# A change to a kernel

A Trainium2 kernel in raw Bass. Each change is traced through the code before it is run; then its result is given, and at the end why.

## The inputs

From the reference program:

~~~python
D_MODEL = 1024
BATCH = 1
SEQ = 512
DEPTH = 1
DEC_BATCH = 8
DEC_SEQ = 4
PAST_LEN = 2048
PAGE_SIZE = 128
N_HEADS = 8
N_KV_HEADS = 2
HEAD_DIM = 64
GQA_GROUP = N_HEADS // N_KV_HEADS
D_ATTN = N_HEADS * HEAD_DIM
D_CONV = D_MODEL - D_ATTN
D_MIX = D_ATTN + D_CONV
D_KV = N_KV_HEADS * HEAD_DIM
D_IN = D_ATTN + 2 * D_KV + 3 * D_CONV
CONV_WIDTH = 3
WINDOW = 128
BLOCK = 128
N_META = 16
N_BUCKETS = 32
MAX_DISTANCE = 128
D_FF = 2816
DN_ALPHA = (2 * DEPTH) ** 0.25
DN_BETA = (8 * DEPTH) ** -0.25
LN_EPS = 1e-5
kernel_name = "hymba_swa_shortconv_macaron_deepnorm_step"
_drawn_inputs = setup_inputs
def setup_inputs(seed: int = 0) -> dict:
    key = jax.random.key(seed)
    ks = jax.random.split(key, 16)
    nrm = lambda k, shape: jax.random.normal(k, shape, jnp.float32)
    x_prompt = nrm(ks[0], (BATCH, SEQ, D_MODEL))
    x_sample = nrm(ks[1], (DEC_BATCH, DEC_SEQ, D_MODEL))
    cache_k = nrm(ks[2], (DEPTH, DEC_BATCH, WINDOW, N_KV_HEADS, HEAD_DIM))
    cache_v = nrm(ks[3], (DEPTH, DEC_BATCH, WINDOW, N_KV_HEADS, HEAD_DIM)) * DN_BETA
    state_conv = nrm(ks[4], (DEPTH, DEC_BATCH, CONV_WIDTH - 1, D_CONV)) * DN_BETA
    meta_tokens = nrm(ks[5], (N_META, D_MODEL))
    rel_bias = 0.5 * nrm(ks[6], (N_BUCKETS, N_HEADS))
    col_scale = jnp.concatenate([
        jnp.ones((D_ATTN + D_KV,), jnp.float32),
        jnp.full((D_KV,), DN_BETA, jnp.float32),
        jnp.ones((2 * D_CONV,), jnp.float32),
        jnp.full((D_CONV,), DN_BETA, jnp.float32)])
    w_in = nrm(ks[7], (DEPTH, D_MODEL, D_IN)) * (D_MODEL ** -0.5) * col_scale
    conv_w = nrm(ks[8], (DEPTH, CONV_WIDTH, D_CONV)) * (CONV_WIDTH ** -0.5)
    attn_sink = nrm(ks[9], (DEPTH, N_HEADS))
    w_out = nrm(ks[10], (DEPTH, D_MIX, D_MODEL)) * (D_MIX ** -0.5) * DN_BETA
    ffn_w_gate = nrm(ks[11], (DEPTH, 2, D_MODEL, D_FF)) * (D_MODEL ** -0.5)
    ffn_w_up = nrm(ks[12], (DEPTH, 2, D_MODEL, D_FF)) * (D_MODEL ** -0.5) * DN_BETA
    ffn_w_down = nrm(ks[13], (DEPTH, 2, D_FF, D_MODEL)) * (D_FF ** -0.5) * DN_BETA
    ln_g = 1.0 + 0.02 * nrm(ks[14], (DEPTH, 3, D_MODEL))
    ln_b = 0.02 * nrm(ks[15], (DEPTH, 3, D_MODEL))
    return {"x_prompt": x_prompt, "x_sample": x_sample, "cache_k": cache_k,
            "cache_v": cache_v, "state_conv": state_conv, "meta_tokens": meta_tokens,
            "rel_bias": rel_bias, "w_in": w_in, "conv_w": conv_w, "attn_sink": attn_sink,
            "w_out": w_out, "ffn_w_gate": ffn_w_gate, "ffn_w_up": ffn_w_up,
            "ffn_w_down": ffn_w_down, "ln_g": ln_g, "ln_b": ln_b}
def setup_inputs(seed=0):
    import zlib
    import numpy as np
    out = dict(_drawn_inputs(seed))
    spreads = {}
    factors = {'meta_tokens': 3.589, 'rel_bias': 3.87, 'attn_sink': 8.0}
    for name, (base, spread) in spreads.items():
        noise = np.random.default_rng([zlib.crc32(name.encode()), seed]).standard_normal(out[name].shape)
        drawn = base * np.exp(spread * noise) if base else spread * noise
        out[name] = __import__('jax').numpy.asarray(drawn.astype(out[name].dtype))
    for name, factor in factors.items():
        out[name] = (out[name] * factor).astype(out[name].dtype)
    return out
~~~

## The kernel

This version passes the check below. Parts that the changes do not touch are left out, as marked.

~~~python
from contextlib import ExitStack
import numpy as np
import concourse.bass as bass
from concourse import mybir
from concourse.alu_op_type import AluOpType as ALU
ACT = mybir.ActivationFunctionType
F32 = mybir.dt.float32
F32R = mybir.dt.float32r
AX_X = mybir.AxisListType.X
P = 128
D_MODEL = 1024
SEQ = 512
N_META = 16
DEC_BATCH = 8
DEC_SEQ = 4
N_HEADS = 8
# ... lines 17 to 22 left out
WINDOW = 128
# ... lines 24 to 30 left out
PROMPT = N_META + SEQ
SAMPLE = DEC_BATCH * DEC_SEQ
TOK = PROMPT + SAMPLE
HALF = TOK // 2
KT = D_MODEL // P
FT = D_FF // P
CT = D_CONV // P
XT = 112
N_XT = TOK // XT
LAST_KEYS = PROMPT - WINDOW
QT = KT // 2
SLOTS = 4
RING = 6
RAWS = 8
N_PAIRS = FT // 2 - 1
# ... lines 46 to 68 left out
UNITS = plan_units()
# ... lines 70 to 74 left out
def pair_unit(f, j):
    return UNITS.index(("st", f, j, 0))
# ... lines 77 to 83 left out
QMAX = 124
SPAN = QMAX + WINDOW
S_COLS = WINDOW + SAMPLE
T_W = WINDOW - 1 + SPAN + 1
# ... lines 88 to 146 left out
FREE, DONE, T_WI = plan_steps()
T_WO = T_WI + 2 * len(WI_ORDER)
T_GU = (0, T_WO + 2 * KT)
def plan_slots():
    ring, last, slot, before = list(range(RING)), {}, [], []
# ... lines 152 to 160 left out
        last[at] = n
# ... lines 162 to 168 left out
def plan_loads():
# ... lines 170 to 176 left out
    last, total, at, before, arrived = {}, [0] * RAWS, {}, {}, {}
    for i, (n, b) in enumerate(keys):
# ... lines 179 to 185 left out
        before[n, b] = last.get(r)
        last[r] = (n, b)
# ... lines 188 to 191 left out
LOADS, RAW, LOAD_BEFORE, ARRIVED = plan_loads()
# ... lines 193 to 211 left out
    return R_FREE + RESIDUALS.index(key) + 1
def r_count(L, c):
    return r_at("wo", L - 2 + c // KT, c % KT) if L in (2, 3) else r_at(L // 4, 1, c, L % 2)
# ... lines 215 to 221 stand in the diff
    valid = (d >= 0) & (d <= WINDOW)
    exact = N_BUCKETS // 2
    df = np.maximum(d, 1).astype(np.float32)
# ... lines 225 to 228 left out
    mask = np.broadcast_to(np.where(valid, 0.0, MASKED).astype(np.float32), (N_HEADS, T_W))
    return one_hot, np.ascontiguousarray(mask)
def build(nc, x_prompt, x_sample, cache_k, cache_v, state_conv, meta_tokens, rel_bias, w_in, conv_w,
# ... lines 232 to 235 left out
    with ctx:
# ... lines 237 to 240 left out
        x_res = sb("x_res", [P, KT, TOK])
# ... lines 242 to 249 left out
        coef = sb("coef", [P, 64])
        sinks = sb("sinks", [P, N_HEADS])
        sink_row = sb("sink_row", [P, 1])
        eps = sb("eps", [P, 1])
        ln_sum = sb("ln_sum", [P, 2, HALF])
# ... lines 255 to 267 left out
        more_raw = sb("more_raw", [P, RAWS - SLOTS, KT * P], F32, ffn_h)
# ... lines 269 to 281 left out
        bias_row = sb("bias_row", [N_HEADS, T_W], F32, early)
# ... lines 283 to 324 left out
        bias = sb("bias", [P, N_HEADS, SPAN], F32, late)
# ... lines 326 to 332 left out
        bias_dram = nc.dram_tensor("bias_dram", (N_HEADS, QMAX, T_W), F32, kind="Internal").ap()
        weights_in = [sem(f"weights_in{i}") for i in range(RAWS)]
        x_in = [sem(f"x_in{i}") for i in range(N_XT)]
        consts_in = sem("consts_in")
        bias_out = sem("bias_out")
# ... lines 338 to 343 left out
        lo_ready = sem("lo_ready")
        lo_pool = sem("lo_pool")
        steps_done = sem("steps_done")
        memset_done = sem("memset_done")
        params_t = sem("params_t")
        coef_ready = sem("coef_ready")
        table_ready = sem("table_ready")
# ... lines 351 to 357 left out
        blocks_summed = sem("blocks_summed")
        p1_copied = sem("p1_copied")
# ... lines 360 to 373 left out
        x_ready = sem("x_ready")
        res_biased = sem("res_biased")
# ... lines 376 to 379 left out
        r_done = sem("r_done")
        sum_done = sem("sum_done")
# ... lines 382 to 386 left out
        var_done = sem("var_done")
# ... lines 388 to 434 left out
        def ln_cols(L):
            return cols(L % 2, L >= 2)
        def ln_width(L):
            return width(L % 2, L >= 2)
        G0, B0, C0 = 0, 24, 48
# ... lines 440 to 454 left out
        h0_sb, h1_sb, c22_sb = (silu_g, h_f32), ln_sum, ln_sq
# ... lines 456 to 484 left out
        LN_PIECES = {3: range(0, 2), 4: range(2, 4), 5: range(4, 8)}
        WO_PIECES = {10: range(0, 2), 11: range(2, 4), 12: range(4, 6), 13: range(6, 8)}
        POOL_LO = tuple(range(4))
# ... lines 488 to 494 stand in the diff
        def rows_count(t, part):
            return 3 * t + part + 1 if t < 3 else 9 + 3 * part + t - 3 + 1
        def y_units(half, pool):
# ... lines 498 to 502 left out
        def squares_of(L, c):
            n = ln_width(L)
            return (ln_sq[:, c % 2, 0:n] if c < 4 else silu_g[:, c - 4, 0:n] if c < 6 else h_f32[:, c - 6, 0:n])
        def copy_v_tiles(act, part):
            act.wait_ge(vt_done, part + 1)
            for i, (slot, src, t0, w) in enumerate(V_TILES[part]):
                last = nc.scalar.activation(v_tok[0:w, slot, :], aux[2 + i // 4][0:w, (i % 4) * P:(i % 4 + 1) * P], ACT.Copy)
            last.then_inc(vt_copied, 1)
# ... lines 511 to 522 left out
        def _(sp):
# ... lines 524 to 529 left out
            def gate_up(f, u):
# ... lines 531 to 533 left out
                sp.dma_start(raw(key, KT), w[:, :, (u // 2) * P:(u // 2 + 1) * P]).then_inc(weights_in[RAW[key]], 16)
            def pair(f, j):
                for b in ("11", "12", "21", "22"):
                    key = (pair_unit(f, j), b)
                    w = (w_gate if b[0] == "1" else w_up)[0, f].rearrange("(k p) n -> p k n", p=P)
                    k0, n0 = (0 if b[1] == "1" else QT), (2 + 2 * j) * P
                    raw_free(key)
                    sp.dma_start(raw(key, QT), w[:, k0:k0 + QT, n0:n0 + 2 * P]).then_inc(weights_in[RAW[key]], 16)
            def down(n):
# ... lines 543 to 546 left out
                sp.dma_start(raw((n, ""), QT)[:, 0:k1 - k0, :],
                             w[:, k0:k1, 2 * P * cp:2 * P * (cp + 1)]).then_inc(weights_in[RAW[n, ""]], 16)
            def load_constants():
                for dst, src in ((hot, one_hot), (bias_row, mask_row), (rel_tab, rel_bias),
# ... lines 551 to 554 left out
                    sp.dma_start(dst if isinstance(dst, bass.AP) else dst[:, :], src).then_inc(consts_in, 16)
                for b in range(4):
                    sp.dma_start(sink_row[32 * b:32 * b + 32, :],
                                  bass.AP(tensor=attn_sink.tensor, offset=0,
                                          ap=[[1, N_HEADS], [0, DEC_SEQ], [1, 1]])).then_inc(consts_in, 16)
            def load_tokens(part):
                for t in X_PARTS[part]:
                    first, end = max(t * XT - N_META, 0), min((t + 1) * XT - N_META, SEQ)
                    at = N_META if t == 0 else 0
                    sp.dma_start(x_rows[at:at + end - first, t, :], x_prompt[0, first:end, :]).then_inc(x_in[t], 16)
                    if t == 0:
                        sp.dma_start(x_rows[0:N_META, 0, :], meta_tokens).then_inc(x_in[t], 16)
# ... lines 567 to 569 left out
            def feed_forward(f):
# ... lines 571 to 587 left out
                for n in down_units(f, 1):
                    if f == 1 and n == down_units(f, 1)[KU * (1 + 3)]:
                        sp.wait_ge(steps_done, FREE[down_units(f, 1)[0]])
# ... lines 591 to 596 left out
            for n, (kind, c) in enumerate(WI_ORDER):
# ... lines 598 to 600 left out
                if kind == "q":
                    for g in range(N_KV):
                        at = (GQA * g + c) * HEAD_DIM
                        sp.dma_start(raw((n, ""), KT)[:, :, g * HEAD_DIM:(g + 1) * HEAD_DIM],
                                     w_in_k[:, :, at:at + HEAD_DIM]).then_inc(weights_in[r], 16)
                else:
                    at = COL0[kind] + c * P
                    sp.dma_start(raw((n, ""), KT), w_in_k[:, :, at:at + P]).then_inc(weights_in[r], 16)
                if n == U_WI + 7:
                    sp.wait_ge(steps_done, T_WI)
                    sp.dma_start(kc_rows[:, :, :], cache_k[0].rearrange("b s g e -> s b (g e)")).then_inc(kc_in, 16)
                    sp.dma_start(st_rows[:, :], state_conv[0].rearrange("b j n -> (b j) n")).then_inc(kc_in, 16)
                    sp.wait_ge(bias_out, 16)
                    sp.dma_start(bias[0:QMAX, :, :],
                                 bass.AP(tensor=bias_dram.tensor, offset=WINDOW - 1,
                                         ap=[[T_W - 1, QMAX], [QMAX * T_W, N_HEADS], [1, SPAN]])).then_inc(bias_in, 16)
# ... lines 617 to 658 left out
            for half in range(2):
                d, g = y_units(half, False), y_units(half, True)
                for t, b in d[:2] + g[:1] + d[2:] + g[1:]:
# ... lines 662 to 665 left out
                    first, end = max(t0, N_META), min(t0 + w, PROMPT)
# ... lines 667 to 675 left out
        def _(pe):
# ... lines 677 to 764 left out
            def pair_step(f, j, s):
                n, q, off = pair_unit(f, j) + s, N_PAIRS * f + j, N_META * f
# ... lines 767 to 849 left out
            def down_both(f, chunk, cp):
                n0 = UNITS.index(("dn", f, chunk, cp, 0, None))
# ... lines 852 to 870 left out
            def down_half(f, cp, half):
                n0 = UNITS.index(("dn", f, 1, cp, 0, half))
# ... lines 873 to 1042 left out
            pe.wait_ge(x_ready, 3 * KT)
# ... lines 1044 to 1057 left out
            for k in range(WO_STEPS):
# ... lines 1059 to 1063 left out
                if k >= 3 and k != 11:
                    pe.wait_ge(r_done, r_count(2, wo_before(k)))
# ... lines 1066 to 1075 left out
                products(acc[wo_bank(k)], n, range(2, KT), *mix, t0=2).then_inc(steps_done, 1)
# ... lines 1077 to 1090 left out
        def _(act):
            def weight_hi(n):
                k = tiles_of(n) * P
                act.wait_ge(weights_in[RAW[n, ""]], ARRIVED[n, ""])
                if BEFORE[n] is not None:
                    act.wait_ge(steps_done, FREE[BEFORE[n]])
                nc.scalar.activation(split_hi(n, 1)[:, 0, 0:k], raw((n, ""), 1)[:, 0, 0:k], ACT.Copy).then_inc(hi_ready, 1)
            def block_hi(f, j, s):
                n0 = pair_unit(f, j)
                n = n0 + s
                src = split_sum(n) if s == 2 else raw((n0, ("11", "12", None, "21", "11", "12", "22")[s]), 1)
                if s in (0, 1, 6):
# ... lines 1103 to 1109 stand in the diff
            def next_hi(n):
                if n is None:
                    return
                if UNITS[n][0] == "st":
# ... lines 1114 to 1116 left out
            def silu(f, half, ab, first=False):
                m = 4 * f + 2 * half + ab
                act.wait_ge(steps_done, DONE["gu", f, 2 * ab, half])
                if m >= 2 or not first:
                    act.wait_ge(h_done, m - 1)
                nc.scalar.activation(silu_g[:, ab, 0:width(half, f)], acc[2 * ab][:, 0:width(half, f)], ACT.Silu).then_inc(silu_done, 1)
            def hidden_hi(f, half, ab):
                m = 4 * f + 2 * half + ab
                act.wait_ge(h_done, m + 1)
                nc.scalar.activation(h_hi[:, ab, cols(half, f)], h_f32[:, ab, 0:width(half, f)], ACT.Copy).then_inc(h_hi_done, 1)
            def combination_hi(f, i):
                act.wait_ge(combined, 4 * f + i + 1)
                if i < 3:
                    dst = t_hi[:, i, :, :]
                else:
                    act.wait_ge(steps_done, FREE[U_GU[f] + 3])
                    dst = x_hi[:, 0:QT, HALF:TOK]
                nc.scalar.activation(dst, t_raw[:, i, :, :], ACT.Copy).then_inc(combo_hi, 1)
            def gate_up_first(f, ahead=0):
                n = U_GU[f] + 4
                if ahead < 1:
                    silu(f, 0, 0, first=f == 0)
                hidden_hi(f, 0, 0)
                if ahead < 2:
                    silu(f, 0, 1, first=f == 0)
# ... lines 1142 to 1184 stand in the diff
                elif s == 6:
                    act.wait_ge(h0_done, q + 1)
                    nc.scalar.activation(h_hi[:, pair_tiles(j), off:HALF], h0[:, :, off:HALF], ACT.Copy).then_inc(h0_hi_done, 1)
                next_hi(following(n))
                if s == 1:
                    act.wait_ge(c11_done, q + 1)
                    nc.scalar.activation(h0[:, :, off:HALF], h0[:, :, off:HALF], ACT.Silu).then_inc(silu_h0, 1)
                elif s == 5:
                    act.wait_ge(h1_done, q + 1)
                    nc.scalar.activation(h_hi[:, pair_tiles(j), HALF:TOK], h1_sb[:, :, :], ACT.Copy).then_inc(h1_hi_done, 1)
            def ln_square(L, chunks=range(KT)):
                for c in chunks:
# ... lines 1197 to 1199 left out
                    nc.scalar.activation(squares_of(L, c), x_res[:, c, ln_cols(L)], ACT.Square).then_inc(squared, 1)
            def sqrt_table(L):
                nc.scalar.activation(warm[:, L:L + 1], eps[:, :], ACT.Sqrt)
            def ln_std(L):
                act.wait_ge(var_done, L + 1)
                if L >= 1:
                    act.wait_ge(scaled, KT * L)
                nc.scalar.activation(rstd[:, 0:ln_width(L)], aux[1][:, 0:ln_width(L)], ACT.Sqrt, bias=eps[:, :]).then_inc(std_done, 1)
            def ln_hi(L, chunks):
                for c in chunks:
                    act.wait_ge(scaled, 8 * L + c + 1)
# ... lines 1211 to 1216 stand in the diff
                nc.scalar.activation(row_std[0:w, t:t + 1], row_mv[0:w, t, 1:2], ACT.Sqrt, bias=eps[0:w, :]
                                     ).then_inc(row_std_done, 1)
            def rows_norm(t, b):
                w = Y_TILES[t][2]
                act.wait_ge(row_shift_done, t + 1)
                act.wait_ge(rows_t, rows_count(t, b))
                nc.scalar.activation(y_rows[0:w, t, 512 * b:512 * b + 512], y_bank(t, b)[0:w, :], ACT.Identity,
                                     scale=row_rstd[0:w, t:t + 1], bias=row_shift[0:w, t:t + 1]).then_inc(rows_normed, 1)
            def down(f):
                units = down_units(f, 1)
                for i, n in enumerate(units):
# ... lines 1228 to 1231 left out
                    if f == 0 and e == 3:
                        ln_std(0)
                    if f == 0 and e in LN_PIECES:
                        ln_hi(0, LN_PIECES[e][:2])
# ... lines 1236 to 1241 stand in the diff
                    if f == 1 and e == 5:
                        rows_norm(*y_units(0, True)[0])
                        rows_norm(*y_units(0, True)[1])
            def feed_forward(f):
                if f == 1:
# ... lines 1247 to 1249 left out
                    silu(f, 0, 0)
                    ln_hi(3, range(0, 4))
                    silu(f, 0, 1)
# ... lines 1253 to 1261 stand in the diff
                    for s in range(7):
                        pair_step(f, j, s)
                for n in down_units(f, 0):
                    next_hi(following(n))
                for j in range(A_PAIRS, N_PAIRS):
                    for s in range(7):
                        pair_step(f, j, s)
                down(f)
            act.dma_start(ident[:, :], identity).then_inc(ident_in, 16)
            def token_copy(part, c):
                cs = x_cols(part)
                act.wait_ge(xt_done, KT * part + c + 1)
                nc.scalar.activation(x_res[:, c, cs], x_bank(part, c)[:, 0:cs.stop - cs.start], ACT.Copy).then_inc(x0_act, 1)
            def token_hi(part, c):
                cs = x_cols(part)
                act.wait_ge((x0_dve, x0_act)[c % 2], (KT * part + c) // 2 + 1)
                nc.scalar.activation(x_hi[:, c, cs], x_res[:, c, cs], ACT.Copy).then_inc(x_hi_done, 1)
# ... lines 1279 to 1297 left out
            def evacuate(m):
                u, half = WI_STEPS[m]
                kind, c = WI_ORDER[u]
                act.wait_ge(steps_done, T_WI + m + 1)
# ... lines 1302 to 1308 left out
                nc.scalar.activation(dst, src, ACT.Copy).then_inc(z_act, 1)
# ... lines 1310 to 1316 left out
            def copy_probs(a):
# ... lines 1318 to 1321 left out
                if b == "s":
                    nc.scalar.activation(p_t[:, 0, 0:P], aux[2][:, 0:P], ACT.Copy).then_inc(pt_copied, 1)
                    nc.scalar.activation(p_t[0:SAMPLE, 1, 0:P], aux[3][0:SAMPLE, 0:P], ACT.Copy).then_inc(pt_copied, 1)
# ... lines 1325 to 1328 left out
                nc.scalar.activation(p_t[0:la, 0, 0:GQA * nq], src[0:la, 0:GQA * nq], ACT.Copy).then_inc(pt_copied, 1)
                nc.scalar.activation(p_t[0:nq, 1, 0:GQA * nq], aux[3][0:nq, 0:GQA * nq], ACT.Copy).then_inc(pt_copied, 1)
# ... lines 1331 to 1344 left out
            def exps(a):
# ... lines 1346 to 1348 left out
                for h in range(heads):
                    nc.scalar.activation(probs[0:rows, a % 3, h, 0:span], probs[0:rows, a % 3, h, 0:span], ACT.Exp,
                                         bias=neg_max[0:rows, a % 3, h:h + 1], accum_out=row_sum[0:rows, a % 3, h:h + 1])
                for h in range(heads):
                    sk = sink_row[:, :] if b == "s" else sinks[0:rows, 4 * g + h:4 * g + h + 1]
                    e = nc.scalar.activation(sink_exp[0:rows, a % 3, h:h + 1], sk, ACT.Exp,
                                             bias=neg_max[0:rows, a % 3, h:h + 1])
                e.then_inc(exps_done, 1)
            def attention(k, odd):
# ... lines 1358 to 1362 left out
                elif 1 <= k < len(ITEMS) + 1:
                    exps(k - 1)
            def split_after(step):
                for n in range(U_WI + SLOTS, U_GU[1] + SLOTS):
                    if FREE[BEFORE[n]] == step + 1:
# ... lines 1368 to 1379 left out
            for m in range(4, len(WI_STEPS)):
                kind = WI_ORDER[WI_STEPS[m][0]][0]
                if m >= AB and (m - AB) % 2 == 0:
                    attention((m - AB) // 2, odd=False)
                if kind == "bg":
# ... lines 1385 to 1390 stand in the diff
                    for i in range(2):
                        nc.scalar.activation(kc_t[:, 4 * i:4 * i + 4, :],
                                             aux[i][:, :].rearrange("p (b s) -> p b s", b=4), ACT.Copy)
                    nc.scalar.activation(u_s[:, :, :, 0:2], aux[2][:, 0:64].rearrange("p (c b j) -> p c b j", c=CT, b=DEC_BATCH),
                                         ACT.Copy).then_inc(kct_copied, 1)
# ... lines 1396 to 1401 left out
            for k in range(WO_STEPS):
# ... lines 1403 to 1413 left out
                if k == 6:
                    act.wait_ge(ut_done, 1)
                    for j in range(2):
                        nc.scalar.activation(u_rows[:, j, :], aux[2 + j][0:DEC_BATCH, :], ACT.Copy).then_inc(ut_copied, 1)
# ... lines 1418 to 1423 stand in the diff
            rows_norm(*y_units(1, True)[0])
            rows_std(5)
            rows_norm(*y_units(1, True)[1])
        @block.vector
        def _(dve):
# ... lines 1429 to 1435 left out
            def block_sum(f, j, i):
                n0, q = pair_unit(f, j), N_PAIRS * f + j
                a11, a12, a21, a22 = [raw((n0, b), 1) for b in ("11", "12", "21", "22")]
                s2 = split_sum(n0 + 2)
                if i == 0:
                    dve.wait_ge(weights_in[RAW[n0, "21"]], ARRIVED[n0, "21"])
                    out, a, b, op = a11, a11, a21, ALU.subtract
                elif i == 1:
                    dve.wait_ge(weights_in[RAW[n0, "22"]], ARRIVED[n0, "22"])
                    out, a, b, op = a21, a21, a22, ALU.add
                elif i == 2:
                    dve.wait_ge(blocks_summed, 4 * q + 1)
                    if BEFORE[n0 + 2] is not None:
# ... lines 1449 to 1455 stand in the diff
                n0 = pair_unit(f, j)
                n = n0 + s
                src = split_sum(n) if s == 2 else raw((n0, ("11", "12", None, "21", "11", "12", "22")[s]), 1)
                dve.wait_ge(hi_ready, n + 1)
                nc.vector.tensor_tensor(split_lo(n, 1), src, split_hi(n, 1).bitcast(F32), ALU.subtract).then_inc(lo_ready, 1)
            def next_lo(n):
# ... lines 1462 to 1467 left out
                if s == 2:
                    block_sum(f, j, 2)
                    block_sum(f, j, 3)
# ... lines 1471 to 1476 stand in the diff
                dve.wait_ge(silu_done, m + 1)
                dve.wait_ge(steps_done, DONE["gu", f, 2 * ab + 1, half])
                if m >= 2 or not first:
                    dve.wait_ge(h_hi_done, m - 1)
                    dve.wait_ge(h_ready, m - 1)
                w = width(half, f)
                nc.vector.scalar_tensor_tensor(h_f32[:, ab, 0:w], silu_g[:, ab, 0:w], 0.5, acc[2 * ab + 1][:, 0:w],
                                               ALU.mult, ALU.mult).then_inc(h_done, 1)
# ... lines 1485 to 1489 left out
            def combination(f, i):
                b11, b12 = x_res[:, 0:QT, 0:HALF], x_res[:, 0:QT, HALF:TOK]
                b21, b22 = x_res[:, QT:KT, 0:HALF], x_res[:, QT:KT, HALF:TOK]
                if f and i == 0:
                    dve.wait_ge(res_biased, 4 * KT)
# ... lines 1495 to 1503 left out
            def gate_up_first(f, ahead=0):
                n = U_GU[f] + 4
                if ahead < 1:
                    hidden(f, 0, 0, first=f == 0)
                hidden_lo(f, 0, 0)
                if ahead < 2:
# ... lines 1510 to 1519 stand in the diff
                next_lo(n + 2)
                hidden_lo(f, 1, 0)
                combination_lo(f, 0)
                next_lo(n + 3)
                hidden(f, 1, 1)
# ... lines 1525 to 1531 left out
            def pair_step(f, j, s):
                n, q, off = pair_unit(f, j) + s, N_PAIRS * f + j, N_META * f
                x, y, z = pair_banks(j)
                h0, tiles = h0_sb[q % 2], pair_tiles(j)
                if s == 1:
                    dve.wait_ge(steps_done, FREE[n])
                    dve.wait_ge(p1_copied, q + 1)
                    nc.vector.tensor_tensor(h0[:, :, off:HALF], h0[:, :, off:HALF], z[:, :, off:HALF], ALU.add
                                            ).then_inc(c11_done, 1)
                elif s == 4:
                    dve.wait_ge(steps_done, FREE[n])
                    dve.wait_ge(p5_copied, q + 1)
                    nc.vector.tensor_tensor(c22_sb[:, :, :], c22_sb[:, :, :], x, ALU.add).then_inc(c22_done, 1)
                elif s == 5:
                    dve.wait_ge(steps_done, FREE[n])
                    dve.wait_ge(u2_copied, q + 1)
                    nc.vector.tensor_tensor(h1_sb[:, :, :], h1_sb[:, :, :], y, ALU.add).then_inc(c12_done, 1)
                elif s == 6:
                    dve.wait_ge(steps_done, FREE[n])
                    dve.wait_ge(silu_h0, q + 1)
                    nc.vector.scalar_tensor_tensor(h0[:, :, off:HALF], h0[:, :, off:HALF], 0.5, x[:, :, off:HALF],
                                                   ALU.mult, ALU.mult).then_inc(h0_done, 1)
                next_lo(following(n))
                if s == 5:
                    dve.wait_ge(silu_h1, q + 1)
                    dve.wait_ge(c22_done, q + 1)
                    nc.vector.scalar_tensor_tensor(h1_sb[:, :, :], h1_sb[:, :, :], 0.5, c22_sb[:, :, :],
                                                   ALU.mult, ALU.mult).then_inc(h1_done, 1)
                elif s == 6:
                    dve.wait_ge(h1_hi_done, q + 1)
                    nc.vector.tensor_tensor(h_lo[:, tiles, HALF:TOK], h1_sb[:, :, :],
                                            h_hi[:, tiles, HALF:TOK].bitcast(F32), ALU.subtract).then_inc(h1_ready, 1)
                    dve.wait_ge(h0_hi_done, q + 1)
                    nc.vector.tensor_tensor(h_lo[:, tiles, off:HALF], h0[:, :, off:HALF],
                                            h_hi[:, tiles, off:HALF].bitcast(F32), ALU.subtract).then_inc(h0_ready, 1)
            def residual_first(f, c, half):
                dve.wait_ge(steps_done, DONE[f, 0, c, half])
                x = x_res[:, c, cols(half, f)]
                nc.vector.scalar_tensor_tensor(x, x, ALPHA, banks[:, down_bank(0, c, half), 0:width(half, f)],
                                               ALU.mult, ALU.add).then_inc(r_done, 1)
            def residual(L, c, bank, step, first=False, last=False):
                half = L % 2
                dve.wait_ge(steps_done, step)
                x = x_res[:, bass.ds(c, 1), ln_cols(L)]
                a = banks[:, bank, 0:ln_width(L)].unsqueeze(1)
                s = ln_sum[:, half:half + 1, 0:ln_width(L)]
                if L in (2, 3):
                    nc.vector.scalar_tensor_tensor(x, x, ALPHA, a, ALU.mult, ALU.add).then_inc(r_done, 1)
# ... lines 1580 to 1592 stand in the diff
            def ln_center(L, chunks=range(KT)):
                dve.wait_ge(mean_done, L + 1)
                for c in chunks:
                    x = x_res[:, c, ln_cols(L)]
                    nc.vector.tensor_tensor(x, x, aux[0][:, 0:ln_width(L)], ALU.subtract).then_inc(centered, 1)
            def ln_sum_squares(L):
                s = squares_of(L, 4)
                for c in range(5, KT):
                    dve.wait_ge(squared, KT * L + c + 1)
                    if c >= 6:
                        dve.wait_ge(sq_dve, 3 * L + c - 5)
                    nc.vector.tensor_tensor(s, s, squares_of(L, c), ALU.add).then_inc(sq_dve, 1)
            def ln_rstd(L):
                dve.wait_ge(std_done, L + 1)
                nc.vector.reciprocal(rstd[:, 0:ln_width(L)], rstd[:, 0:ln_width(L)]).then_inc(rstd_done, 1)
                dve.wait_ge(rstd_done, L + 1)
            def ln_scale(L, chunks):
                for c in chunks:
                    x = x_res[:, c, ln_cols(L)]
                    g = G0 + 8 * (L // 2) + c
                    nc.vector.scalar_tensor_tensor(x, x, coef[:, g:g + 1], rstd[:, 0:ln_width(L)], ALU.mult, ALU.mult
                                                   ).then_inc(scaled, 1)
            def ln_lo(L, chunks):
                for c in chunks:
                    b = B0 + 8 * (L // 2) + c
                    dve.wait_ge(x_hi_done, KT * (2 + L) + c + 1)
                    nc.vector.scalar_tensor_tensor(x_lo[:, c, ln_cols(L)], x_res[:, c, ln_cols(L)],
                                                   coef[:, b:b + 1], x_hi[:, c, ln_cols(L)].bitcast(F32),
                                                   ALU.add, ALU.subtract).then_inc(x_ready, 1)
            def ln_apply(L, chunks):
                for c in chunks:
# ... lines 1624 to 1652 left out
            def rows_out(half, i):
# ... lines 1654 to 1658 left out
                nc.vector.scalar_tensor_tensor(y_rows[0:w, t, feats], y_rows[0:w, t, feats], row_rstd[0:w, t:t + 1],
                                               b_row[0:w, feats], ALU.mult, ALU.add).then_inc(y_dve, 1)
            def down_first(f):
                if f:
                    dve.wait_ge(res_biased, 4 * KT)
# ... lines 1664 to 1670 left out
            def down(f):
                for i, n in enumerate(down_units(f, 1)):
                    cp, ku, half = UNITS[n][3:6]
                    if half is None and ku == KU - 1:
                        for c in range(2):
                            for h in range(2):
                                residual(4 * f + h, c, down_bank(1, c, h), DONE[f, 1, c, h], first=c == 0)
# ... lines 1678 to 1689 stand in the diff
                    if f == 0 and e in LN_PIECES:
                        ln_apply(0, LN_PIECES[e][:2])
                    next_lo(following(n))
# ... lines 1693 to 1711 left out
            def parameters():
                dve.wait_ge(params_t, 1)
                nc.vector.tensor_copy(coef[:, 0:60], aux[0][:, 0:60]).then_inc(coef_ready, 1)
                dve.wait_ge(params_t, 2)
                nc.vector.tensor_tensor(bias_row[:, :], bias_row[:, :], aux[1][0:N_HEADS, 0:T_W], ALU.add
                                        ).then_inc(table_ready, 1)
# ... lines 1718 to 1738 left out
            nc.vector.memset(warm[:, 0:1], 0.0).then_inc(r_done, R_FREE)
            def token_copy(part, c):
                cs = x_cols(part)
                dve.wait_ge(xt_done, KT * part + c + 1)
                nc.vector.tensor_copy(x_res[:, c, cs], x_bank(part, c)[:, 0:cs.stop - cs.start]).then_inc(x0_dve, 1)
            def token_lo(part, c):
                cs = x_cols(part)
                dve.wait_ge(x_hi_done, KT * part + c + 1)
                nc.vector.tensor_tensor(x_lo[:, c, cs], x_res[:, c, cs], x_hi[:, c, cs].bitcast(F32), ALU.subtract
                                        ).then_inc(x_ready, 1)
# ... lines 1749 to 1775 left out
            def conv_input(m):
                u, half = WI_STEPS[m]
                c = WI_ORDER[u][1]
                dve.wait_ge(steps_done, T_WI + m + 1)
# ... lines 1780 to 1783 left out
                if half == 0:
                    last = nc.vector.tensor_tensor(u_p[:, c, 2:2 + HALF], cg, src[:, 0:HALF], ALU.mult)
                else:
                    n = PROMPT - HALF
                    nc.vector.tensor_tensor(u_p[:, c, 2 + HALF:2 + PROMPT], cg[:, 0:n], src[:, 0:n], ALU.mult)
                    last = nc.vector.tensor_tensor(
                        u_s[:, c, :, 2:2 + DEC_SEQ], cg[:, n:HALF].rearrange("p (b t) -> p b t", b=DEC_BATCH),
                        src[:, n:HALF].rearrange("p (b t) -> p b t", b=DEC_BATCH), ALU.mult)
                last.then_inc(z_dve, 1)
            def gate(m):
# ... lines 1794 to 1796 left out
                dve.wait_ge(steps_done, T_WI + m + 1)
# ... lines 1798 to 1807 left out
            def mask_and_max(a):
# ... lines 1809 to 1817 left out
                if b == "s":
                    if g == 0:
                        dve.wait_ge(bias_s_in, 16 * 16)
                    nc.vector.scalar_tensor_tensor(probs[:, a % 3, 0, 0:span], aux[0][:, 0:span], SCALE,
                                                   bias_s[:, g, :], ALU.mult, ALU.add).then_inc(masked, 1)
                    sk = sink_row[:, :]
                else:
                    q0, nq = BLOCKS[b]
                    first = WINDOW - min(WINDOW, q0)
                    for i in range(2):
                        s = aux[i][0:rows, :].rearrange("p (h s) -> p h s", h=2)[:, :, 0:span]
                        last = nc.vector.scalar_tensor_tensor(
                            probs[0:rows, a % 3, 2 * i:2 * i + 2, 0:span], s, SCALE,
                            bias[0:rows, 4 * g + 2 * i:4 * g + 2 * i + 2, first:first + span], ALU.mult, ALU.add)
                    last.then_inc(masked, 1)
# ... lines 1833 to 1840 left out
            def denominators(a):
# ... lines 1842 to 1844 left out
                nc.vector.tensor_tensor(den, den, sink_exp[0:rows, a % 3, 0:heads], ALU.add).then_inc(den_done, 1)
# ... lines 1846 to 1848 left out
                for h in range(heads):
                    p = probs[0:rows, a % 3, h, 0:span]
                    last = nc.vector.tensor_scalar(p, p, r_den[0:rows, a % 3, h:h + 1], None, ALU.mult)
                last.then_inc(probs_ready, 1)
# ... lines 1853 to 1880 left out
            dve.wait_ge(steps_done, T_WI)
# ... lines 1882 to 1885 left out
            for m in range(len(WI_STEPS)):
# ... lines 1887 to 1894 left out
                if m == AB - 1:
                    dve.wait_ge(z_act, z_count(AB - 1, "act"))
                    dve.wait_ge(zero_done, 2)
                    for kv in range(N_KV):
                        rows = slice(kv * HEAD_DIM, (kv + 1) * HEAD_DIM)
                        for h in range(GQA):
                            dst = q_diag[rows, :, :].rearrange("p j (b g t) -> p (j b) g t", b=4, t=DEC_SEQ)[:, :, GQA * kv + h]
                            last = nc.vector.tensor_copy(
                                dst, q_t[rows, h, PROMPT:TOK].rearrange("p (b t) -> p b t", t=DEC_SEQ))
                    last.then_inc(qd_ready, 1)
                if m > AB and (m - AB) % 2 == 1:
                    attention((m - AB) // 2, odd=True)
            for k in range(WO_STEPS):
# ... lines 1908 to 1910 left out
                if k % KT == 0:
                    dve.wait_ge(res_biased, KT * (1 + k // KT))
                if k == 0:
                    dve.wait_ge(steps_done, T_WO)
                    nc.vector.memset(x_res[:, :, 0:N_META], 0.0)
                    nc.vector.memset(x_hi[:, 0:QT, 0:N_META].bitcast(F32), 0.0)
                    nc.vector.memset(x_lo[:, 0:QT, 0:N_META].bitcast(F32), 0.0)
                if k == 8:
                    ln_center(2)
                residual(2 + k // KT, k % KT, wo_bank(k), T_WO + k + 1, first=k % KT == 0, last=k % KT == KT - 1)
                if k == 8:
                    ln_sum_squares(2)
# ... lines 1923 to 1939 left out
            rows_out(1, 1)
            rows_gain(1, 3)
            rows_out(1, 2)
# ... lines 1943 to 1964 stand in the diff
                nc.gpsimd.tensor_tensor(split_lo(n, 1)[:, 0, k:], raw((n, ""), 1)[:, 0, k:],
                                        split_hi(n, 1)[:, 0, k:].bitcast(F32), ALU.subtract).then_inc(lo_pool, 1)
            def ln_sum_squares(L):
                s = ln_sum[:, L % 2, 0:ln_width(L)]
                for c in range(1, 4):
                    pool.wait_ge(squared, KT * L + c + 1)
                    if c >= 2:
                        pool.wait_ge(sq_pool, 3 * L + c - 1)
                    nc.gpsimd.tensor_tensor(s, squares_of(L, 0) if c == 1 else s, squares_of(L, c), ALU.add
                                            ).then_inc(sq_pool, 1)
            def convolve(e):
# ... lines 1976 to 1982 left out
                for j in range(3):
                    w = C0 + CT * j + c
                    at = half * HALF + j
                    last = nc.gpsimd.tensor_scalar(taps[:, j, 0:n], u_p[:, c, at:at + n], coef[:, w:w + 1], None, ALU.mult)
                    if half:
                        last = nc.gpsimd.tensor_scalar(
                            taps[:, j, n:HALF].rearrange("p (b t) -> p b t", b=DEC_BATCH),
                            u_s[:, c, :, j:j + DEC_SEQ], coef[:, w:w + 1], None, ALU.mult)
                last.then_inc(taps_done, 1)
                pool.wait_ge(taps_done, e + 1)
                nc.gpsimd.tensor_tensor(taps[:, 0, :], taps[:, 0, :], taps[:, 1, :], ALU.add).then_inc(taps_added, 1)
                pool.wait_ge(taps_added, 2 * e + 1)
                nc.gpsimd.tensor_tensor(conv[:, half, c % 2, :], taps[:, 0, :], taps[:, 2, :], ALU.add
# ... lines 1996 to 2005 stand in the diff
                    if m == WI_STEPS.index((WI_ORDER.index(("h", 0)), 0)):
                        pool.wait_ge(zero_done, 2)
# ... lines 2008 to 2020 stand in the diff
                    w, feats = Y_TILES[t][2], slice(512 * b, 512 * b + 512)
                    y = y_rows[0:w, t, feats]
                    pool.wait_ge(rows_normed, 2 * half + i + 1)
                    nc.gpsimd.tensor_tensor(y, y, g_row[0:w, feats], ALU.mult).then_inc(rows_pool, 1)
                    pool.wait_ge(rows_pool, 2 * half + i + 1)
                    nc.gpsimd.tensor_tensor(y, y, b_row[0:w, feats], ALU.add).then_inc(y_pool, 1)
# ... lines 2027 to 2044 left out
~~~

## The check

Each version is built for the chip and then run in the instruction-level simulator with its race detector on. The run must end, and the outputs must be finite and agree with the reference within bounds. A version can fail by a data race, a semaphore race, a deadlock, NaN or inf, wrong values, a read of memory that it has not written, or a refusal by the build. The simulator fills memory that was never written with NaN and refuses most reads of bytes that still belong to an earlier tile.

## Change 1, to the kernel above

~~~diff
--- before.py
+++ after.py
@@ -215,7 +215,7 @@
 def sum_count(L, c):
     if L >= 2:
         return (KT - 1) * L + c + 1
-    return 1 + (2 * c + L if c < 2 else 2 + c + L * (KT - 3))
+    return 2 * (L + 1) if c < 2 else 3 + c + L * (KT - 3)
 R_FREE = 4
 def bias_constants():
     d = 2 * WINDOW - 1 - np.arange(T_W)
@@ -488,7 +488,6 @@
         POOL_TILES = 3
         def pool_count(n):
             return POOL_LO.index(n) + 1
-        POOL_SUMS = (2, 3)
         def y_bank(t, b):
             return (aux + acc[2:4])[2 * (t % 3) + b]
         STAT_PARTS = ((0, 4), (4, 7), (7, 8))
@@ -1103,7 +1102,7 @@
                     key = (n0, ("11", "12", "22")[s // 1 if s < 2 else 2])
                     act.wait_ge(weights_in[RAW[key]], ARRIVED[key])
                 else:
-                    act.wait_ge(blocks_summed, 4 * (N_PAIRS * f + j) + {4: 1, 3: 2, 2: 3, 5: 4}[s])
+                    act.wait_ge(blocks_summed, 4 * (N_PAIRS * f + j) + ({4: 1, 2: 2, 5: 3, 3: 4} if j == 0 else {4: 1, 3: 2, 2: 3, 5: 4})[s])
                 if BEFORE[n] is not None:
                     act.wait_ge(steps_done, FREE[BEFORE[n]])
                 nc.scalar.activation(split_hi(n, 1), src, ACT.Copy).then_inc(hi_ready, 1)
@@ -1142,43 +1141,55 @@
                 hidden_hi(f, 0, 1)
                 next_hi(n)
                 next_hi(n + 1)
-                combination_hi(f, 1)
-                silu(f, 1, 0)
+                if f:
+                    bias_residual(3, range(KT))
+                    silu(f, 1, 0)
+                    combination_hi(f, 1)
+                else:
+                    combination_hi(f, 1)
+                    silu(f, 1, 0)
                 combination_hi(f, 0)
+                if f == 0:
+                    act.wait_ge(table_ready, 1)
+                    act.dma_start(bias_dram, bias_row[:, :].unsqueeze(1).to_broadcast([N_HEADS, QMAX, T_W])).then_inc(bias_out, 16)
                 next_hi(n + 2)
                 hidden_hi(f, 1, 0)
                 next_hi(n + 3)
                 silu(f, 1, 1)
+                product_copy(f, 0, 0)
                 combination_hi(f, 2)
+                hidden_hi(f, 1, 1)
                 next_hi(n + 4)
-                hidden_hi(f, 1, 1)
+                product_copy(f, 0, 2)
+                combination_hi(f, 3)
                 next_hi(n + 5)
-                combination_hi(f, 3)
-            def pair_step(f, j, s):
-                n, q, off = pair_unit(f, j) + s, N_PAIRS * f + j, N_META * f
+            def product_copy(f, j, s):
+                n, q = pair_unit(f, j) + s, N_PAIRS * f + j
                 x, y, z = pair_banks(j)
-                h0 = h0_sb[q % 2]
+                act.wait_ge(steps_done, FREE[n])
                 if s == 0:
-                    act.wait_ge(steps_done, FREE[n])
                     if j == 0:
                         act.wait_ge(h_done, 4 * f + 4)
                     elif j == 1:
                         act.wait_ge(h_ready, 4 * f + 4)
                     else:
                         act.wait_ge(h0_ready, q - 1)
-                    nc.scalar.activation(h0[:, :, :], x, ACT.Copy).then_inc(p1_copied, 1)
+                    nc.scalar.activation(h0_sb[q % 2][:, :, :], x, ACT.Copy).then_inc(p1_copied, 1)
                 elif s == 2:
-                    act.wait_ge(steps_done, FREE[n])
                     if j:
                         act.wait_ge(h1_done, q)
                     elif f:
                         act.wait_ge(var_done, 4)
                     nc.scalar.activation(h1_sb[:, :, :], x, ACT.Copy).then_inc(u2_copied, 1)
-                elif s == 3:
-                    act.wait_ge(steps_done, FREE[n])
+                else:
                     if j:
                         act.wait_ge(h1_done, q)
                     nc.scalar.activation(c22_sb[:, :, :], y, ACT.Copy).then_inc(p5_copied, 1)
+            def pair_step(f, j, s):
+                n, q, off = pair_unit(f, j) + s, N_PAIRS * f + j, N_META * f
+                h0 = h0_sb[q % 2]
+                if s == 3 or (s in (0, 2) and j):
+                    product_copy(f, j, s)
                 elif s == 5:
                     act.wait_ge(c12_done, q + 1)
                     nc.scalar.activation(h1_sb[:, :, :], h1_sb[:, :, :], ACT.Silu).then_inc(silu_h1, 1)
@@ -1211,6 +1222,12 @@
                     b = B0 + 8 * (L // 2) + c
                     nc.scalar.activation(x_hi[:, c, ln_cols(L)], x_res[:, c, ln_cols(L)], ACT.Identity,
                                          bias=coef[:, b:b + 1]).then_inc(x_hi_done, 1)
+            def bias_residual(L, chunks):
+                for c in chunks:
+                    act.wait_ge(x_ready, KT * (2 + L) + c + 1)
+                    b = B0 + 8 * (L // 2) + c
+                    x = x_res[:, c, ln_cols(L)]
+                    nc.scalar.activation(x, x, ACT.Identity, bias=coef[:, b:b + 1]).then_inc(res_biased, 1)
             def rows_std(t):
                 w = Y_TILES[t][2]
                 act.wait_ge(mv_done, t + 1)
@@ -1236,6 +1253,8 @@
                     next_hi(following(n))
                     if f == 0 and e in LN_PIECES:
                         ln_hi(0, LN_PIECES[e][2:])
+                    if f == 0 and e in (7, 8):
+                        bias_residual(0, range(4 * (e - 7), 4 * (e - 6)))
                     if f == 1 and e == 3:
                         for t in range(3):
                             rows_std(t)
@@ -1253,9 +1272,6 @@
                     ln_hi(3, range(4, KT))
                     act.wait_ge(outputs_out, 16 * MIXER_OUTS)
                 gate_up_first(f, ahead=f + 1)
-                if f == 0:
-                    act.wait_ge(table_ready, 1)
-                    act.dma_start(bias_dram, bias_row[:, :].unsqueeze(1).to_broadcast([N_HEADS, QMAX, T_W])).then_inc(bias_out, 16)
                 for j in range(A_PAIRS):
                     if f == 0 and j == A_PAIRS - 1:
                         act.wait_ge(bias_out, 16)
@@ -1385,6 +1401,8 @@
                     gate_hi(m)
                 elif kind != "h":
                     evacuate(m)
+                if 4 <= m < 4 + KT:
+                    bias_residual(1, [m - 4])
                 split_after(T_WI + m)
                 if m == PREP:
                     act.wait_ge(kct_done, 1)
@@ -1418,6 +1436,8 @@
                     nc.scalar.activation(u_rows[0:2, 2, :], aux[1][0:2, :], ACT.Copy).then_inc(ut_copied, 1)
                 if k in WO_PIECES:
                     ln_hi(2, WO_PIECES[k])
+                if k >= 14:
+                    bias_residual(2, range(4 * (k - 14), 4 * (k - 13)))
             feed_forward(1)
             rows_std(3)
             rows_std(4)
@@ -1449,7 +1469,7 @@
                         dve.wait_ge(steps_done, FREE[BEFORE[n0 + 2]])
                     out, a, b, op = s2, a22, a11, ALU.subtract
                 else:
-                    dve.wait_ge(blocks_summed, 4 * q + 3)
+                    dve.wait_ge(blocks_summed, 4 * q + (2 if j == 0 else 3))
                     out, a, b, op = a12, a12, s2, ALU.subtract
                 nc.vector.tensor_tensor(out, a, b, op).then_inc(blocks_summed, 1)
             def block_lo(f, j, s):
@@ -1471,6 +1491,7 @@
                 block_lo(f, j, s)
                 if s == 1:
                     block_sum(f, j, 0)
+                if s == (2 if j == 0 else 1):
                     block_sum(f, j, 1)
             def hidden(f, half, ab, first=False):
                 m = 4 * f + 2 * half + ab
@@ -1510,10 +1531,13 @@
                     hidden(f, 0, 1, first=f == 0)
                 hidden_lo(f, 0, 1)
                 next_lo(n)
+                if f:
+                    hidden(f, 1, 0)
                 next_lo(n + 1)
                 combination(f, 0)
                 combination(f, 1)
-                hidden(f, 1, 0)
+                if f == 0:
+                    hidden(f, 1, 0)
                 combination_lo(f, 1)
                 if f == 0:
                     parameters()
@@ -1580,13 +1604,13 @@
                 else:
                     dve.wait_ge(r_done, r_at(L // 4, 0, c, half))
                     nc.vector.tensor_tensor(x, x, a, ALU.add).then_inc(r_done, 1)
-                if last or L in POOL_SUMS or L >= 4:
+                if last or L >= 4 or first:
                     return
                 dve.wait_ge(r_done, r_count(L, c))
-                if first:
+                if c == 1:
                     if L >= 2:
                         dve.wait_ge(var_done, L - 1)
-                    nc.vector.tensor_copy(s, x).then_inc(sum_done, 1)
+                    nc.vector.tensor_tensor(s, x_res[:, bass.ds(0, 1), ln_cols(L)], x, ALU.add).then_inc(sum_done, 2)
                 else:
                     dve.wait_ge(sum_done, sum_count(L, c - 1))
                     nc.vector.tensor_tensor(s, s, x, ALU.add).then_inc(sum_done, 1)
@@ -1678,12 +1702,12 @@
                     e = i - KU * C_PAIRS
                     if f == 0 and e == 0:
                         ln_center(0)
-                    if f == 0 and e == 2:
-                        ln_sum_squares(0)
                     if f == 0 and e == 3:
                         ln_rstd(0)
                     if half is not None and ku == 0:
                         residual(4 * f + half, 2 * cp, down_bank(1, 2 * cp, half), DONE[f, 1, 2 * cp, half])
+                    if f == 0 and e == 0:
+                        ln_sum_squares(0)
                     if half is not None and ku == KU - 1:
                         c = 2 * cp + 1
                         residual(4 * f + half, c, down_bank(1, c, half), DONE[f, 1, c, half], last=c == KT - 1)
@@ -1943,22 +1967,6 @@
             rows_out(1, 3)
         @block.gpsimd
         def _(pool):
-            def residual_shift(L):
-                for c in range(KT):
-                    pool.wait_ge(x_ready, KT * (2 + L) + c + 1)
-                    b = B0 + 8 * (L // 2) + c
-                    x = x_res[:, c, ln_cols(L)]
-                    nc.gpsimd.tensor_scalar(x, x, coef[:, b:b + 1], None, ALU.add).then_inc(res_biased, 1)
-            def residual_sum(L, c):
-                s = ln_sum[:, L % 2, 0:ln_width(L)]
-                pool.wait_ge(r_done, r_count(L, c))
-                if c == 1:
-                    pool.wait_ge(var_done, L - 1)
-                    nc.gpsimd.tensor_tensor(s, x_res[:, 0, ln_cols(L)], x_res[:, 1, ln_cols(L)], ALU.add
-                                            ).then_inc(sum_done, 2)
-                else:
-                    pool.wait_ge(sum_done, sum_count(L, c - 1))
-                    nc.gpsimd.tensor_tensor(s, s, x_res[:, c, ln_cols(L)], ALU.add).then_inc(sum_done, 1)
             def weight_lo(n):
                 pool.wait_ge(hi_ready, n + 1)
                 k = (KT - POOL_TILES) * P
@@ -1996,10 +2004,8 @@
                                         ).then_inc(taps_added, 1)
             for n in range(4):
                 weight_lo(n)
-            pool.wait_ge(coef_ready, 1)
             for L in range(2):
                 ln_sum_squares(L)
-                residual_shift(L)
             for m in range(AB, len(WI_STEPS)):
                 u, half = WI_STEPS[m]
                 if WI_ORDER[u][0] == "h":
@@ -2008,13 +2014,9 @@
                         pool.wait_ge(kct_copied, 1)
                     convolve(CONV_ORDER.index((WI_ORDER[u][1], half)))
             for k in range(WO_STEPS):
-                if 1 <= k % KT <= KT - 2:
-                    residual_sum(2 + k // KT, k % KT)
                 if k == 8:
                     ln_sum_squares(2)
             ln_sum_squares(3)
-            residual_shift(2)
-            residual_shift(3)
             pool.wait_ge(norm_rows_in, 32)
             for half in range(2):
                 for i, (t, b) in enumerate(y_units(half, True)):
~~~

### Trace

1. Hunks in order.
 - `sum_count`: new counts for L below 2.
 - `POOL_SUMS` is dropped.
 - `block_hi`: new `blocks_summed` counts when j is 0.
 - ACT `gate_up_first`/`product_copy`: copies of steps 0 and 2 of pair 0 move earlier, the `bias_dram` DMA moves earlier, and for f=1 silu and `bias_residual(3)` move. Buffers are h0, `ln_sum` and `ln_sq`.
 - `bias_residual` is added on ACT (`x_res`, `coef`, `res_biased`), with calls in `down`, the WI loop, the WO loop and `gate_up_first`.
 - DVE `block_sum(3)`: its wait count changes.
 - DVE `next_lo`: `block_sum(1)` runs at s=2 when j is 0.
 - DVE `gate_up_first`: `hidden(f, 1, 0)` moves for f=1.
 - DVE `residual`: chunk 1 adds chunks 0 and 1 and increments `sum_done` by 2, now for L 2 and 3 too.
 - DVE `down`: `ln_sum_squares(0)` moves to e=0.
 - GpSimd loses `residual_shift`, `residual_sum` and the `coef_ready` wait.

2. Do the new sum counts match the increments?
 - For f=0 the loop runs c=0 (h=0, 1), where `first` returns. At c=1, h=0 gives 2 and h=1 gives 4. The formula `2 * (L + 1)` gives 2 and 4.
 - L=0, c=2 raises the count to 5, and `3 + c` is 5. c=6 gives 9, and c=7 is `last` and returns.
 - L=1 runs from 10 at c=2 to 14 at c=6; 3+6+5 is 14.
 - L=2, c=1 gives 16, and 7*2+1+1 is 16. c=6 gives 21. L=3 goes from 23 to 28.
 The counts agree.

3. Does the chunk-1 add read a finished chunk 0? `dve.wait_ge(r_done, r_count(L, c))` covers c=1. For L 2 and 3, chunk 0 is incremented one k earlier by the same FIFO engine. The overwrite of `s` for L at or above 2 is guarded by `dve.wait_ge(var_done, L - 1)`, as the removed GpSimd code had it. This is ordered.

4. `res_biased` order on ACT: L=0 (8) in `down(0)`, L=1 (16) at m=4..11, L=2 (24) at k=14 and 15, L=3 (32) in `gate_up_first(1)`. DVE waits for 8 at k=0, 16 at k=8 and 32 before f=1's combinations, so each threshold is reached by the right layer. Each in-place write waits `x_ready, KT * (2 + L) + c + 1`, which follows the `x_lo` read. The `x_hi` read is ordered through `x_hi_done`, for which the `x_lo` instruction waits, and `scaled` plus `x_ready` order the DVE writes. `ACT.Identity` with a `[P, 1]` bias on SBUF is the form `ln_hi` already uses, so the operand is legal.

5. f=1, possible cycle: ACT issues `bias_residual(3)`, then `silu(1,1,0)`, then `combination_hi(1,1)`. DVE runs `next_lo(n)`, `hidden(1,1,0)`, `next_lo(n+1)`, then the combinations. `hidden` at m=6 needs `silu_done` 7 and `h_hi_done`, `h_ready` 5, from `hidden_hi(1,0,0)` and `hidden_lo(1,0,0)`, both already issued. `next_hi(n+1)` precedes the silu. No cycle appears in the printed lines, provided that `ln_lo(3)` comes before; its call is left out.

6. Order of the block sums for j=0. Unit s=1 runs `block_sum(f, j, 0)`. Unit s=2 runs sums 2 and 3, then `block_lo`, then `block_sum(f, j, 1)`. `blocks_summed` for q=0 becomes 1 (sum 0), 2 (sum 2), 3 (sum 3), 4 (sum 1). ACT's `{4: 1, 2: 2, 5: 3, 3: 4}` maps s=4 to "11" after sum 0, s=2 to `split_sum` after sum 2, s=5 to "12" after sum 3, and s=3 to "21" after sum 1. `block_sum(3)` waits for 2 and reads `s2`. The counts are consistent, and pairs with j above 0 keep 1, 2, 3, 4 in the old order.

7. Counts are not arrivals: which waits moved with sum 1? It holds `dve.wait_ge(weights_in[RAW[n0, "22"]], ARRIVED[n0, "22"])`. Sum 2 computes `s2 = a22 - a11`, from `out, a, b, op = s2, a22, a11, ALU.subtract`, and so reads raw block "22". Its own waits are `dve.wait_ge(blocks_summed, 4 * q + 1)` and, where `BEFORE` is set, `steps_done`. Before the change, sum 1 ran first on DVE and its wait covered sum 2's read. Now, for j=0, sum 2 precedes that wait.

8. Is "22" ordered by another route?
 - Sum 0 waits only on "21".
 - `hi_ready` for s=0 and s=1 carries ACT's waits on "11" and "12". ACT waits on "22" only at s=6, after this point. For s=2, ACT waits on `blocks_summed` 2, which is sum 2 itself.
 - SP loads the blocks as "11", "12", "21", "22" with separate DMAs and no completion wait between "21" and "22". The Trainium skill's DMA page states that completion is not FIFO per issuing engine and that the completion semaphore is the only ordering. So "21" having landed, or a later issue time, proves nothing about "22".
 - `steps_done` concerns the ring slot of `split_sum`, not this raw slot. "22" has its own raw key and arrival count.
 The read of `a22` by sum 2 for q=0, and for f=1's j=0, has nothing ordering it after the DMA write in the printed lines. The head of `next_lo` is left out, but it is not in the diff, and sum 2 had no need of a wait there before.

9. Does the other operand of sum 3 have the same fault? It reads `a12`, and DVE waited `hi_ready` n0+2 at `block_lo` s=1, after ACT's "12" wait. That read is covered.

10. Early `product_copy(f,0,0)` waits `h_done, 4 * f + 4`, so the `silu_g` reads by `hidden(f,1,1)` are finished. DVE reaches that hidden after `next_lo(n + 3)`, whose hi ACT has already issued. `product_copy(f,0,2)` for f=1 waits `var_done, 4` before writing `ln_sum`. Whether PE's step n0+2 needs `combination_hi(3)` is in left-out lines.

11. The `bias_dram` DMA now makes ACT wait on `table_ready` mid-sequence. DVE's `parameters()` follows `combination_lo(f, 1)`, which needs `combination_hi(1)`, already issued. PE's point for `params_t` is left out. Moving `ln_sum_squares(0)` to e=0 needs ACT's squares, whose call is also left out. Neither shows a cycle.

12. The removed GpSimd `coef_ready` wait served only `residual_shift`. `convolve` also reads `coef`, but much later, after WI products that depend on normalised data scaled by `coef`. It stays ordered through those waits.

13. The sum counts, the bias move and the buffer reuse hold in the printed lines. What decides is sum 2 of pair 0, which reads raw block "22" before the only DVE wait for its DMA. In practice the data may well have landed by then, so wrong values or a stale read are less certain than the unordered pair itself. The race exists on every schedule as a missing order, and it is met in the first pair of the first feed-forward. The forecast is a data race between SP's "22" load and DVE's `block_sum(f, 0, 2)`.

Verdict before the run: it fails with a data race (chance of passing: 7 in 100).

### Result

The version failed with a data race.

~~~text
RaceCondition: Single-core race (core 0)
READ(more_raw) without proper synchronization with prior op WRITE(more_raw) that updates weights_in7 to 160, but this READ only waited on weights_in7 >= 144. The prior op is SDMA packets on HWDGE queue of SP (qSPDynamicHW) engines 0,1,2,3,4,5,6,7,8,9,10,11,12,13,14,15 (#215 on engine 0).
Prior Instruction I-388 :  SP DMACopy wait:S[lo_ready]>=102 out=[dt.float32@more_raw_set+3072:[[4096, 128], [256, 4], [1, 256]]] in=[dt.float32@in_ffn_w_up_set+4325632:[[2816, 128], [360448, 4], [1, 256]]] queue=qSPDynamicHW mode=Copy oob_is_err=True cce_op=AluOpType.bypass single_packet=False ant_dge_precooked=True  update:S[weights_in7]+=16
Current Instruction I-12021 : DVE TensorTensor wait:S[steps_done]>=189 out=[dt.float32@w_sum_set+2048:[[4096, 128], [1, 1024]]] in=[dt.float32@more_raw_set+3072:[[4096, 128], [1, 1024]], dt.float32@more_raw_set:[[4096, 128], [1, 1024]]] op=AluOpType.subtract  update:S[blocks_summed]++1
Prior Instruction Traceback:
  File
~~~

## Trying a fix

Steps 7 and 8 found this fault. The SP load is block "22" (`w_up`, offset 4325632 = 1536 * 2816 + 256: `f` 1, `j` 0) in raw slot 7; I-12021 is sum 2. Its arrival count is 160; sum 2 has only 144 and needs its own wait.

~~~diff
--- before.py
+++ after.py
@@ -1465,4 +1465,5 @@
                     out, a, b, op = a21, a21, a22, ALU.add
                 elif i == 2:
+                    dve.wait_ge(weights_in[RAW[n0, "22"]], ARRIVED[n0, "22"])
                     dve.wait_ge(blocks_summed, 4 * q + 1)
                     if BEFORE[n0 + 2] is not None:
~~~

The wait orders sum 2 after the whole load of "22" for both feed-forwards and leaves the new order of the sums alone; for `j` above 0 it repeats sum 1's wait. SP issues the load without needing sum 2 as far as printed, and DVE waited for the same count earlier in the old order, so a deadlock is unlikely. The main risk is a hidden fault in the moved `ln_sum_squares(0)`, the early copies or `bias_residual`, which rest partly on left-out lines. Chance of passing: 84 in 100.

The patched version passed the check.

The pass confirms that sum 2 lacked the arrival wait, and no second fault showed; the patched version was not run on a chip. The patch cures the fault: DVE now waits for block "22" before it reads `a22`, and the new order of the sums stays. For `j` above 0 the wait adds nothing, because sum 1 has already made it. The change keeps all its parts. No hunk was tested alone, so none is proven by itself.

## Why change 1 failed

The rule is the Trainium skill's, on its DMA page: a load's data is known to have landed only once its completion semaphore has the full count. In the kernel before the change, `block_sum(f, j, 1)` ran first on DVE, and its wait on "22" also protected sum 2's read. A chip could be harmed too: no wait of DVE before sum 2 covered the load of "22", so DVE could subtract from stale bytes (not run).

The trace in hindsight. Steps 7 and 8 decided it.

Step 13 places the race "in the first pair of the first feed-forward", while the reported pair is the first of the second feed-forward. Step 8 had named both. Why the pair with f = 0 was not reported first does not follow from the printed lines.

The recounts in steps 2, 5 and 6 agree with the code. Steps 5, 10 and 11 leaned on left-out lines. The patched version keeps every part of the change, so under the simulator those doubts showed no fault.

To carry over. When an instruction that carries a DMA-arrival wait is moved later on its engine, list every instruction that now precedes it and touches the same loaded block, and check that each is still ordered after that block's full count, by its own wait, an earlier wait on its engine or a chain through another engine.
